# A change to a kernel

A Trainium2 kernel in raw Bass for eight cores. Each change is traced through the code before it is run; then its result is given, and at the end why.

## The reference

~~~python
import math
import jax, jax.numpy as jnp
from jax import lax
import numpy as np
D_MODEL = 2048
BATCH = 4
SEQ = 4096
DEPTH = 1
CHUNK = 64
Q_BLOCK = 128
EPS = 1e-6
NEG_INF = -1e30
ROPE_THETA = 10000.0
MLA_HEADS = 8
Q_LORA = 512
KV_LORA = 256
QK_NOPE = 128
QK_ROPE = 64
V_HEAD = 128
MLA_WIDTH = MLA_HEADS * V_HEAD
FOX_HEADS = 8
FOX_HEAD_DIM = 128
FOX_WIDTH = FOX_HEADS * FOX_HEAD_DIM
MIX_WIDTH = MLA_WIDTH + FOX_WIDTH
IN_SPLITS = (Q_LORA, KV_LORA, QK_ROPE, FOX_WIDTH, FOX_WIDTH, FOX_WIDTH, FOX_HEADS)
IN_DIM = sum(IN_SPLITS)
FFN_HIDDEN = ((8 * D_MODEL // 3 + 255) // 256) * 256
kernel_name = "hybrid_mla_fox_parallel_heads"
def rms_norm(x, g):
    xf = x.astype(jnp.float32)
    y = xf * lax.rsqrt(jnp.mean(xf * xf, axis=-1, keepdims=True) + EPS)
    return y.astype(x.dtype) * g
def apply_rope(x, cos, sin):
    half = x.shape[-1] // 2
    x1, x2 = x[..., :half], x[..., half:]
    return jnp.concatenate([x1 * cos - x2 * sin, x2 * cos + x1 * sin], axis=-1)
def block_attention(q, k, v, scale, causal_unit, log_decay=None):
    B, H, S, _ = q.shape
    dv = v.shape[-1]
    n_blocks = S // Q_BLOCK
    key_unit = jnp.arange(S) // causal_unit
    def one_block(i):
        start = i * Q_BLOCK
        q_i = lax.dynamic_slice_in_dim(q, start, Q_BLOCK, axis=2)
        t = start + jnp.arange(Q_BLOCK)
        s = jnp.einsum('bhqd,bhkd->bhqk', q_i, k).astype(jnp.float32) * scale
        if log_decay is not None:
            c_i = lax.dynamic_slice_in_dim(log_decay, start, Q_BLOCK, axis=2)
            s = s + c_i[..., :, None] - log_decay[..., None, :]
        allowed = key_unit[None, :] <= (t // causal_unit)[:, None]
        s = jnp.where(allowed, s, NEG_INF)
        p = jax.nn.softmax(s, axis=-1).astype(v.dtype)
        return jnp.einsum('bhqk,bhkd->bhqd', p, v)
    out = lax.map(one_block, jnp.arange(n_blocks))
    return out.transpose(1, 2, 0, 3, 4).reshape(B, H, S, dv)
def setup_inputs(seed: int = 0) -> dict:
    key = jax.random.key(seed)
    ks = jax.random.split(key, 20)
    def nrm(k, shape, fan_in):
        return jax.random.normal(k, shape, jnp.float32) * fan_in ** -0.5
    def gain(k, shape):
        return 1.0 + 0.02 * jax.random.normal(k, shape, jnp.float32)
    x = jax.random.normal(ks[0], (BATCH, SEQ, D_MODEL), jnp.float32)
    offset = jax.random.randint(ks[1], (BATCH,), 0, 4096, dtype=jnp.int32)
    positions = (jnp.arange(SEQ, dtype=jnp.int32)[None, :] + offset[:, None]).astype(jnp.int32)
    return {
        "x": x,
        "positions": positions,
        "g_attn_norm": gain(ks[2], (DEPTH, D_MODEL)),
        "w_in": nrm(ks[3], (DEPTH, D_MODEL, IN_DIM), D_MODEL),
        "b_forget": jax.random.uniform(ks[4], (DEPTH, FOX_HEADS), jnp.float32, 1.0, 4.0),
        "g_q_lat": gain(ks[5], (DEPTH, Q_LORA)),
        "w_uq": nrm(ks[6], (DEPTH, Q_LORA, MLA_HEADS * (QK_NOPE + QK_ROPE)), Q_LORA),
        "g_kv_lat": gain(ks[7], (DEPTH, KV_LORA)),
        "w_ukv": nrm(ks[8], (DEPTH, KV_LORA, MLA_HEADS * (QK_NOPE + V_HEAD)), KV_LORA),
        "g_out_mla": gain(ks[9], (DEPTH, MLA_WIDTH)),
        "g_out_fox": gain(ks[10], (DEPTH, FOX_WIDTH)),
        "w_out": nrm(ks[11], (DEPTH, MIX_WIDTH, D_MODEL), MIX_WIDTH),
        "g_ffn_norm": gain(ks[12], (DEPTH, D_MODEL)),
        "w_gate": nrm(ks[13], (DEPTH, D_MODEL, FFN_HIDDEN), D_MODEL),
        "w_up": nrm(ks[14], (DEPTH, D_MODEL, FFN_HIDDEN), D_MODEL),
        "w_down": nrm(ks[15], (DEPTH, FFN_HIDDEN, D_MODEL), FFN_HIDDEN),
        "g_final_norm": gain(ks[16], (D_MODEL,)),
    }
def reference(x, positions, g_attn_norm, w_in, b_forget, g_q_lat, w_uq, g_kv_lat,
              w_ukv, g_out_mla, g_out_fox, w_out, g_ffn_norm, w_gate, w_up, w_down,
              g_final_norm):
    B, S, _ = x.shape
    inv_freq = ROPE_THETA ** (-jnp.arange(0, QK_ROPE, 2, dtype=jnp.float32) / QK_ROPE)
    ang = positions.astype(jnp.float32)[..., None] * inv_freq
    cos = jnp.cos(ang)[:, :, None, :].astype(x.dtype)
    sin = jnp.sin(ang)[:, :, None, :].astype(x.dtype)
    split_idx = list(np.cumsum(IN_SPLITS)[:-1])
    for l in range(DEPTH):
        h = rms_norm(x, g_attn_norm[l])
        proj = h @ w_in[l]
        q_lat, kv_lat, k_rope, fq, fk, fv, f_logit = jnp.split(proj, split_idx, axis=-1)
        q = (rms_norm(q_lat, g_q_lat[l]) @ w_uq[l]).reshape(B, S, MLA_HEADS, QK_NOPE + QK_ROPE)
        q_nope, q_pe = q[..., :QK_NOPE], q[..., QK_NOPE:]
        q_pe = apply_rope(q_pe, cos, sin)
        kv = (rms_norm(kv_lat, g_kv_lat[l]) @ w_ukv[l]).reshape(B, S, MLA_HEADS, QK_NOPE + V_HEAD)
        k_nope, v_mla = kv[..., :QK_NOPE], kv[..., QK_NOPE:]
        k_pe = apply_rope(k_rope[:, :, None, :], cos, sin)
        k_pe = jnp.broadcast_to(k_pe, (B, S, MLA_HEADS, QK_ROPE))
        q_mla = jnp.concatenate([q_nope, q_pe], axis=-1).transpose(0, 2, 1, 3)
        k_mla = jnp.concatenate([k_nope, k_pe], axis=-1).transpose(0, 2, 1, 3)
        v_mla = v_mla.transpose(0, 2, 1, 3)
        o_mla = block_attention(q_mla, k_mla, v_mla, 1.0 / math.sqrt(QK_NOPE + QK_ROPE), CHUNK)
        o_mla = o_mla.transpose(0, 2, 1, 3).reshape(B, S, MLA_WIDTH)
        q_fox = fq.reshape(B, S, FOX_HEADS, FOX_HEAD_DIM).transpose(0, 2, 1, 3)
        k_fox = fk.reshape(B, S, FOX_HEADS, FOX_HEAD_DIM).transpose(0, 2, 1, 3)
        v_fox = fv.reshape(B, S, FOX_HEADS, FOX_HEAD_DIM).transpose(0, 2, 1, 3)
        log_f = jax.nn.log_sigmoid(f_logit.astype(jnp.float32) + b_forget[l].astype(jnp.float32))
        c = jnp.cumsum(log_f.transpose(0, 2, 1), axis=-1)
        o_fox = block_attention(q_fox, k_fox, v_fox, 1.0 / math.sqrt(FOX_HEAD_DIM), 1, c)
        o_fox = o_fox.transpose(0, 2, 1, 3).reshape(B, S, FOX_WIDTH)
        mixed = jnp.concatenate([rms_norm(o_mla, g_out_mla[l]), rms_norm(o_fox, g_out_fox[l])], axis=-1)
        x = x + mixed @ w_out[l]
        h2 = rms_norm(x, g_ffn_norm[l])
        x = x + (jax.nn.silu(h2 @ w_gate[l]) * (h2 @ w_up[l])) @ w_down[l]
    return rms_norm(x, g_final_norm)
~~~

## The kernel

This version passes the check below. Parts that the changes do not touch are left out, as marked.

~~~python
import contextlib
import math
import numpy as np
import concourse.bass as bass
import concourse.mybir as mybir
from concourse.bass_utils import run_bass_kernel_spmd
F32 = mybir.dt.float32
BF16 = mybir.dt.bfloat16
I32 = mybir.dt.int32
U8 = mybir.dt.uint8
AF = mybir.ActivationFunctionType
ALU = mybir.AluOpType
AX = mybir.AxisListType
D = 2048
S = 4096
NB = 32
NO = 16
FF = 5632
NCH = FF // 128
EPS = 1e-6
QSCALE = 1.0 / math.sqrt(192.0)
FSCALE = 1.0 / math.sqrt(128.0)
# ... lines 23 to 28 stand in the diff
    def __init__(self, eng, fn, dma_sem):
        self.eng = eng
        self.fn = fn
        self.deps = []
        self.needed = False
# ... lines 34 to 37 left out
class Prog:
# ... lines 39 to 45 left out
    def op(self, eng, fn, reads=(), writes=(), dma_sem=None):
        o = Op(eng, fn, dma_sem)
        deps = []
        for b in list(reads) + list(writes):
            if b not in self.state:
                self.state[b] = [list(self.inherit.get(_base(b), [])), []]
        for b in reads:
            deps.extend(self.state[b][0])
            if _base(b) == "ps":
                deps.extend(r for r in self.state[b][1] if r.eng != eng)
        for b in writes:
            st = self.state[b]
            deps.extend(st[0])
            deps.extend(st[1])
        seen = set()
        for d in deps:
            if id(d) in seen or d is o:
                continue
# ... lines 64 to 70 stand in the diff
        for b in reads:
            rl = self.state[b][1]
            if dma_sem is None:
                for i_ in range(len(rl)):
                    if rl[i_].eng == eng and rl[i_].dma_sem is None:
                        del rl[i_]
                        break
            rl.append(o)
        for b in writes:
            self.state[b] = [[o], []]
        tag = ("d", dma_sem) if dma_sem is not None else ("e", eng)
        for b in list(reads) + list(writes):
            self.touch.setdefault(_base(b), {})[tag] = o
        if dma_sem is not None:
            self.last_dma[dma_sem] = o
        self.ops[eng].append(o)
        return o
    def emit(self):
        nc = self.nc
        sem_names = set()
        for e in ENGS:
            for o in self.ops[e]:
                if o.dma_sem is not None:
                    sem_names.add("d_" + o.dma_sem)
        sem_names = sorted(sem_names)
        all_names = ["e_" + e for e in ENGS] + sem_names
        with contextlib.ExitStack() as st:
            sems = {n: st.enter_context(nc.semaphore(n)) for n in all_names}
            cnt = {n: 0 for n in all_names}
            for e in ENGS:
                for o in self.ops[e]:
                    if o.dma_sem is not None:
                        n = "d_" + o.dma_sem
# ... lines 104 to 109 left out
            blk = st.enter_context(nc.Block())
            def run(engobj, e):
                waited = {}
                for o in self.ops[e]:
# ... lines 114 to 118 left out
                    for n, v in need.items():
                        if waited.get(n, 0) >= v:
# ... lines 121 to 124 left out
                    if o.dma_sem is not None:
# ... lines 126 to 140 left out
        self.P = P
# ... lines 142 to 155 left out
        off = self.top
# ... lines 157 to 163 left out
        self.P.inherit[name] = inh
# ... lines 165 to 171 left out
    def at(self, name, shape, dt, off):
        self.uid += 1
        name = "%s#%d" % (name, self.uid)
        n = 1
        for s in shape:
            n *= s
        size = n * _DTSZ[dt]
        assert off % 64 == 0 and off + size <= ARENA_BYTES, (name, off, size)
        inh = []
        for (nm, o, s) in self.dead + self.live:
            if o < off + size and off < o + s:
                inh.extend(self.P.touch.get(nm, {}).values())
        self.P.inherit[name] = inh
        self.dead.append((name, off, size))
        v = self.a[:, off:off + size].bitcast(dt)
        if len(shape) == 2:
            v = v.rearrange("p (a b) -> p a b", a=shape[0])
        elif len(shape) == 3:
            v = v.rearrange("p (a b c) -> p a b c", a=shape[0], b=shape[1])
        return name, v
# ... lines 192 to 198 left out
def build_program():
# ... lines 200 to 226 left out
    tri_d = din("c_tri", [128, 128])
    ones_d = din("c_ones", [128, 128])
# ... lines 229 to 233 left out
    def scratch(name, shape, dt=BF16):
        return nc.dram_tensor(name, list(shape), dt, kind="Internal").ap()
    KTM = scratch("s_ktm", [8, 128, S])
    KTF = scratch("s_ktf", [8, 128, S])
    VM = scratch("s_vm", [S, 1024])
    VF = scratch("s_vf", [S, 1024])
    QTN = scratch("s_qtn", [8, 128, S // 2])
    QTP = scratch("s_qtp", [8, 64, S // 2])
    QTF = scratch("s_qtf", [8, 128, S // 2])
# ... lines 243 to 249 stand in the diff
    H2S = scratch("s_h2", [8, 128, 16, 128])
    with contextlib.ExitStack() as es:
        arena_t = es.enter_context(nc.sbuf_tensor("arena", [128, ARENA_BYTES], U8))
        ps_all = es.enter_context(nc.psum_tensor("bank", [128, 4096], F32))[:]
        banks = [ps_all[:, i * 512:(i + 1) * 512] for i in range(8)]
        P = Prog(nc)
        A = Arena(P, arena_t[:])
        BK = [("ps", i) for i in range(8)]
        def bf_bank(i):
            return banks[i][:].bitcast(BF16).rearrange("p (a b) -> p a b", a=8)
        def dma(q, out, in_, reads, writes, sem):
            return P.op(q, lambda e: e.dma_start(out=out, in_=in_), reads=reads, writes=writes, dma_sem=sem)
        def mm(out, lhsT, rhs, start, stop, reads, writes):
            return P.op("pe", lambda e: e.matmul(out, lhsT=lhsT, rhs=rhs, start=start, stop=stop), reads=reads, writes=writes)
        def tr(out, in_, reads, writes):
            return P.op("pe", lambda e: e.transpose(out=out, in_=in_, identity=identb), reads=list(reads) + [k_identb], writes=writes)
        def act(out, in_, func, reads, writes, bias=None, scale=None, accum=None):
            kw = {}
            if bias is not None:
                kw["bias"] = bias
            if scale is not None:
                kw["scale"] = scale
            if accum is not None:
                kw["accum_out"] = accum
            return P.op("act", lambda e: e.activation(out=out, in_=in_, func=func, **kw), reads=reads, writes=writes)
        def amul(out, in_, c, reads, writes):
            return P.op("act", lambda e: e.mul(out=out, in_=in_, mul=c), reads=reads, writes=writes)
        def tcopy(eng, out, in_, reads, writes):
            if eng == "act":
                return P.op("act", lambda e: e.copy(out=out, in_=in_), reads=reads, writes=writes)
            return P.op(eng, lambda e: e.tensor_copy(out=out, in_=in_), reads=reads, writes=writes)
        def tt(eng, out, in0, in1, op, reads, writes):
            return P.op(eng, lambda e: e.tensor_tensor(out=out, in0=in0, in1=in1, op=op), reads=reads, writes=writes)
# ... lines 283 to 288 left out
        def memset(eng, ap, val, writes):
            return P.op(eng, lambda e: e.memset(ap, val), writes=writes)
# ... lines 291 to 294 left out
        k_identf, identf = A.alloc("identf", [128], F32)
# ... lines 296 to 329 left out
        NT = 8
# ... lines 331 to 358 left out
        for ri, (tl, kt) in enumerate(((cosT, k_cos), (sinT, k_sin), (t1, k_t1))):
            for q in range(4):
                dma("act", ROPE[ri][:, q * 1024:(q + 1) * 1024], tl[q * 32:(q + 1) * 32, :], [kt], [("ROPE", ri, q)], "rope")
        rope_keys = [("ROPE", ri, q) for ri in range(3) for q in range(4)]
# ... lines 363 to 374 left out
        off_xs = A.live[-1][1]
        k_sq, sq = A.alloc("sq", [2, 4, 512], BF16)
        off_sq = A.live[-1][1]
# ... lines 378 to 384 left out
        k_cs, cs = A.alloc("cs", [512], F32)
# ... lines 386 to 396 left out
        def nbank():
            b = bkc_[0] % 7
            bkc_[0] += 1
            return b
# ... lines 401 to 555 left out
        for blk in range(1, 4):
# ... lines 557 to 561 left out
        q0 = [lambda: st0.__setitem__("ql", u_ql(0)), lambda: u_Q(0, 0), lambda: u_qln(0, st0["ql"])]
# ... lines 563 to 569 left out
        o_ = off_kl
# ... lines 571 to 576 left out
        kKT, KTb, kV, Vb = [], [], [], []
        for sl in range(2):
            k_, t_ = A.at("KT%d" % sl, [S], BF16, o_ + 57344 + sl * 20608)
            kKT.append(k_)
            KTb.append(t_)
            k_, t_ = A.at("V%d" % sl, [NB, 130], BF16, o_ + 65536 + sl * 20608)
# ... lines 583 to 593 left out
        for sl in range(2):
            memset("dve", Vb[sl][:, :, 128:130], 1.0, [(kV[sl], "ones")])
        o_ = off_h1
        k_bg, biasg = A.at("biasg", [4, NB, 8], F32, o_)
        k_wr, wrel = A.at("wrel", [NO, 8], F32, o_ + 4096)
        k_negc, negc = A.at("negc", [NB, 8], F32, o_ + 4608)
        k_maskF, maskF = A.at("maskF", [2, 2, 128], BF16, o_ + 5632)
        k_maskM, maskM = A.at("maskM", [2, 2, 128], F32, o_ + 7680)
        k_osb, osb = A.at("osb", [2, 4, 129], F32, o_ + 9728)
        k_rcb, rcb = A.at("rcb", [2, 4], F32, o_ + 13888)
        k_of, of32 = A.at("of32", [512], F32, o_ + 14336)
        o_ = off_xs
        k_trif, trif = A.at("trif", [128], F32, o_)
        k_onesf, onesf = A.at("onesf", [128], F32, o_ + 512)
        k_z, z = A.at("z", [NB, 8], F32, o_ + 1024)
        k_l, lpos = A.at("lpos", [NB, 8], F32, o_ + 2048)
        k_tb, tbc = A.at("tbc", [NB, 8], F32, o_ + 3072)
# ... lines 611 to 620 stand in the diff
        tt("dve", z, flog, bfg.unsqueeze(1).broadcast_to([128, NB, 8]), ALU.add, flog_keys + [k_bfg], [k_z])
        ts("dve", z, z, -80.0, None, ALU.max, None, [k_z], [k_z])
        act(lpos, z, AF.Exp, [k_z], [k_l], scale=-1.0)
        act(lpos, lpos, AF.Ln, [k_l, k_oneb], [k_l], bias=oneb, scale=1.0)
# ... lines 625 to 630 left out
        def c_chain1():
# ... lines 632 to 639 left out
            for a in range(1, NO):
                tt("dve", Sx[:, a, :], Sx[:, a - 1, :], psum_[:, a - 1, :], ALU.add, [(k_Sx, a - 1), k_ps], [(k_Sx, a)])
            sxk = [(k_Sx, a) for a in range(NO)]
            for o, view, oview in ((0, own_v, oth_v), (1, oth_v, own_v)):
                dv = g4(dlt[:, o, :].unsqueeze(2).broadcast_to([128, NO, 8]))
                tt("dve", view(pre), oview(tbc), dv, ALU.mult, [k_tb, k_dlt], [(k_pre, o)])
                tt("dve", view(pre), view(pre), g4(Sx), ALU.add, [(k_pre, o)] + sxk, [(k_pre, o)])
# ... lines 647 to 661 stand in the diff
        for f in lu[8:]:
# ... lines 663 to 669 stand in the diff
        k_PT, PT = A.at("PT", [8, 512], BF16, o_ + 36864)
        k_sq2, osq = A.at("osq", [512], F32, o_ + 45056)
        k_obf, obf = A.at("obf", [2, 4, 128], BF16, o_ + 47104)
        o_ = off_sq
# ... lines 674 to 680 stand in the diff
        k_kpeT, kpeT = A.at("kpeT", [S], BF16, o_ + 17408)
        QTs = ((k_Q0, QT0), (k_Q1, QT1))
        dma("sp", gout, g_out.partition_broadcast(128), [], [k_gout], "c12")
# ... lines 684 to 689 stand in the diff
        def head_loads(q, hi):
            if hi >= 16:
                return
            hh = HORD[hi]
            fox = hh >= 8
            h = hh % 8
            sl = hi % 2
            sx = q[0]
            kq, QT = QTs[sl]
            KTsrc, Vsrc, Qsrc = (KTF, VF_v, QTF) if fox else (KTM, VM_v, QTN)
            ktag, vtag, qtag = ("KTF", "VF", "QTF") if fox else ("KTM", "VM", "QTN")
            for i in range(4):
                dma(q, KTb[sl][:, i * 1024:(i + 1) * 1024], KTsrc[h][:, i * 1024:(i + 1) * 1024],
                    [(ktag, h, 2 * i), (ktag, h, 2 * i + 1)], [(kKT[sl], i)], "KT%d_%d%s" % (sl, i, sx))
                dma(q, Vb[sl][:, i * 8:(i + 1) * 8, 0:128], Vsrc[:, i * 8:(i + 1) * 8, h * 128:(h + 1) * 128],
# ... lines 705 to 711 stand in the diff
        head_loads("pool", 1)
# ... lines 713 to 721 stand in the diff
            r = s2c[0] % 4
            s2c[0] += 1
# ... lines 724 to 733 stand in the diff
                mm(banks[b][:, 0:512], wuqp[:, k, o + c * 128:o + (c + 1) * 128], qnt[:, g, k], k == 0, k == 3, [k_wuqp, (k_qnt, g)], [BK[b]])
            dst, kd = ((qa, k_qa), (qb, k_qb))[half]
            stt("dve", dst, banks[b][:, 0:512], QSCALE, cq[:, half], ALU.mult, ALU.mult, [BK[b]] + [(k_cq, half, i) for i in range(4)], [kd])
            if half == 1:
                r = sslot()
                tt("dve", stg[:, r], qa, qb, ALU.add, [k_qa, k_qb], [(k_stg, r)])
                dma("sp", QTP_f[c * 128:(c + 1) * 128, g * 512:(g + 1) * 512], stg[:, r], [(k_stg, r)], [("QTP", c, g)], "stg%d" % r)
        def m_qn(g, h):
# ... lines 742 to 746 left out
            dma("sp", QTN[h][:, g * 512:(g + 1) * 512], stg[:, r], [(k_stg, r)], [("QTN", h, g)], "stg%d" % r)
        def m_kn(t, h):
            b = fbank()
            for k in range(2):
                mm(banks[b][:, 0:512], wkn[:, k, h * 128:(h + 1) * 128], kvn[:, t, k], k == 0, k == 1, [k_wkn, (k_kvn, t)], [BK[b]])
            r = sslot()
            tcopy("dve", stg[:, r], banks[b][:, 0:512], [BK[b]], [(k_stg, r)])
            dma("sp", KTM[h][:, t * 512:(t + 1) * 512], stg[:, r], [(k_stg, r)], [("KTM", h, t)], "stg%d" % r)
        def m_v(t, blk, hf):
            n = t * 4 + blk
            v = n % 2
# ... lines 758 to 767 stand in the diff
                    filler.append((430, lambda t=t, blk=blk, hf=hf: m_v(t, blk, hf)))
            for h in range(8):
# ... lines 770 to 804 stand in the diff
            return [(k_PT, u["pslot"] + j) for j in range(len(u["tys"]))]
        def t_qk(u):
            sl = u["hi"] % 2
            fox = u["hh"] >= 8
            kq, QT = QTs[sl]
            W = 512 - 128 * u["i"]
            q0 = u["g"] * 512 + 128 * u["i"]
            for j, ty in enumerate(u["tys"]):
                n = blk_n(u["m"], ty)
# ... lines 814 to 819 stand in the diff
                       [k_kpeT, (k_kpeT, "z"), (k_QP, sl), (k_QP, sl, "z")], [BK[b]])
# ... lines 821 to 873 stand in the diff
            P.op("dve", lambda e, o=rcb[:, gs].unsqueeze(2), i_=osb[:, gs, :, 128:129]: e.reciprocal(out=o, in_=i_), reads=ok, writes=[(k_rcb, gs)])
            tt("dve", of3, osb[:, gs, :, 0:128], rcb[:, gs].unsqueeze(2).broadcast_to([128, 4, 128]), ALU.mult, ok + [(k_rcb, gs)], [k_of])
            tt("dve", obf[:, gs], of3, gout[:, hh * 128:(hh + 1) * 128].unsqueeze(1).broadcast_to([128, 4, 128]), ALU.mult, [k_of, k_gout], [(k_obf, gs)])
            tt("dve", osq, of32, of32, ALU.mult, [k_of], [k_sq2])
# ... lines 878 to 905 stand in the diff
        def pre_wo():
            for ct in range(4):
                k_, t_ = A.at("wo%d" % ct, [16, 512], BF16, off_kl + ct * 16384 if ct < 3 else off_fk)
                k_wo.append(k_)
                wo.append(t_)
                for q in range(4):
                    dma("pool", t_[:, q * 4:(q + 1) * 4, :], w_out_v[:, q * 4:(q + 1) * 4, ct * 512:(ct + 1) * 512], [], [(k_, q)], ("wkl%d" % q, "wvf%d" % q, "wfk%d" % q, "wfk%d" % (4 + q))[ct])
            for r in range(3):
                k_, t_ = A.at("xr%d" % r, [D], F32, (off_xs, off_xs + 8192, off_sq + 8192)[r])
# ... lines 915 to 921 left out
        def ot_load(gi):
            g = GORD[gi]
            sl = gi % 2
            if gi < 2:
                k_, t_ = A.at("OTg%d" % sl, [16, 512], BF16, off_kl + 57344 + sl * 20608)
                k_OTg.append(k_)
                OTg.append(t_)
            for i in range(2):
                dma("pool", OTg[sl][:, i * 8:(i + 1) * 8, :], OTS_v[:, i * 8:(i + 1) * 8, g * 512:(g + 1) * 512],
                    [("OTS", c, g) for c in range(i * 8, (i + 1) * 8)], [(k_OTg[sl], i)], "OTg%d_%d" % (sl, i))
        gcount = [0]
        fi, credit = 0, 0.0
        U = len(units)
        nfox = sum(1 for u in units if u["hh"] >= 8)
        for step in range(U + 8):
            if step < U:
# ... lines 938 to 946 stand in the diff
            while events and events[0][0] <= step:
                events.pop(0)[1]()
            if step < nfox:
                credit += act_cost(units[step]) - pe_cost(units[step])
                while fi < len(filler) and filler[fi][0] <= credit:
                    credit -= filler[fi][0]
                    filler[fi][1]()
                    fi += 1
            if step == nfox - 9:
                while fi < len(filler):
                    filler[fi][1]()
# ... lines 958 to 964 stand in the diff
        ot_load(1)
        A.release(p1_mark)
        A.release(attn_mark)
        k_ssum, ssum = A.alloc("ssum", [4, 8], F32)
        k_ss2, ss2 = A.alloc("ss2", [NO], F32)
        k_rs2, rs2 = A.alloc("rs2", [NO], F32)
        k_ss3, ss3 = A.alloc("ss3", [NO], F32)
# ... lines 972 to 978 left out
        for o in (off_h1, off_h1 + 4096, off_h1 + 8192, off_h1 + 12288, off_kl + 73856, off_sq + 25600):
            k_, t_ = A.at("wgu", [16, 128], BF16, o)
# ... lines 981 to 985 left out
        def gu_load(c):
            for j, wv in enumerate((w_gate_v, w_up_v)):
                sl = 2 * (c % 3) + j
# ... lines 989 to 1006 left out
        def norm2(bi):
            r, s_ = bi % 3, bi % 2
            xk = [(k_xr[r], ct) for ct in range(4)]
# ... lines 1010 to 1015 left out
        def norm2_tr(bi):
            s_ = bi % 2
            for half in range(2):
                tb = 6 + half
                bv = bf_bank(tb)
# ... lines 1021 to 1030 left out
        for bi in range(NO):
            if bi % 4 == 0:
                g = GORD[bi // 4]
                P.op("dve", lambda e, o=ssum[:, g], i_=ssq_att[:, 4 * g:4 * g + 4].rearrange("p a (q h) -> p (a q) h", q=2): e.tensor_reduce(out=o, in_=i_, axis=AX.X, op=ALU.add),
                     reads=[(k_ssa, g, hh) for hh in range(16)], writes=[(k_ssum, g)])
# ... lines 1036 to 1046 left out
        k_x1, x1 = A.at("x1", [8, D], F32, off_kl)
# ... lines 1048 to 1057 left out
        def ffn_unit(tg, c, tt_):
            sl = 2 * (c % 3)
# ... lines 1060 to 1069 left out
        def down(cs_, i):
            for ct in range(4):
                bk = 6 + dcnt[0] % 2
                dcnt[0] += 1
                for ci, c in enumerate(cs_):
                    ga = (c // 4) % 2
                    mm(banks[bk], aT[:, ga, c % 4, i * 128:(i + 1) * 128], wd[:, c % 8, ct * 512:(ct + 1) * 512], ci == 0, ci == len(cs_) - 1,
                       [(k_aT, ga, c % 4, i // 4), (k_wd, c % 8)], [BK[bk]])
                xs_ = x1[:, i, ct * 512:(ct + 1) * 512]
# ... lines 1079 to 1088 stand in the diff
            for i in range(8):
                dma("sp", x1[:, i, :], X1S[tg * 8 + i], [("X1S", tg * 8 + i)], [(k_x1, i, ct) for ct in range(4)], "xo%d" % i)
        x1_load(0)
        for tg in range(2):
            c0 = tg * NCH
            for g in range(NG):
                for cg in range(4):
# ... lines 1096 to 1101 left out
                    if c == 0:
                        norm2_tr(NO - 1)
                        dma("sp", gfin, g_fin.partition_broadcast(128), [], [k_gfin], "c14")
                if 1 <= g < NG - 1:
                    for i in range(8):
                        down(range(c0 + 4 * g - 4, c0 + 4 * g), i)
            if tg == 0:
                for i in range(8):
                    dma("sp", h2T[:, :, i * 128:(i + 1) * 128], H2S[i], [("H2S", i)], [(k_h2T, i, 0), (k_h2T, i, 1)], "h2l%d" % i)
# ... lines 1111 to 1116 stand in the diff
def own_blocks(par):
    r = []
    for j in range(8):
        r += [4 * j, 4 * j + 3] if par == 0 else [4 * j + 1, 4 * j + 2]
    return r
def key_order(par):
# ... lines 1123 to 1127 left out
def _consts(par):
    ob, tb = own_blocks(par), own_blocks(1 - par)
    p = np.arange(128)
    maskM = np.zeros((128, 2, 2, 128), np.float32)
# ... lines 1132 to 1137 left out
        for ty in range(2):
# ... lines 1139 to 1187 left out
        b, par = c // 2, c % 2
        ob, ko = own_blocks(par), key_order(par)
# ... lines 1190 to 1202 left out
        b, par = c // 2, c % 2
        out[b].reshape(NB, 128, D)[own_blocks(par)] = res.results[c]["out"].reshape(NO, 128, D)
    return out
~~~

## The check

Each version is built for the chip and then run in the instruction-level simulator with its race detector on. The run must end, and the outputs must be finite and agree with the reference within bounds. A version can fail by a data race, a semaphore race, a deadlock, NaN or inf, wrong values, a read of memory that it has not written, or a refusal by the build. The simulator fills memory that was never written with NaN and refuses most reads of bytes that still belong to an earlier tile.

## Change 1, to the kernel above

~~~diff
--- before.py
+++ after.py
@@ -23,6 +23,7 @@
 PI = float(np.pi)
 NEG = -1.0e30
 ARENA_BYTES = 211968
+GROUPED = ("c", "ca", "c2", "c3", "cs", "cq0", "cq1", "pos", "rope", "cb", "cl0", "cl1", "cr0", "cr1", "x0a")
 ENGS = ("pe", "act", "dve", "pool", "sp")
 class Op:
     __slots__ = ("eng", "fn", "deps", "needed", "count", "dma_sem")
@@ -64,7 +65,7 @@
             seen.add(id(d))
             if d.eng == "pe" and eng == "pe" and d.dma_sem is None and dma_sem is None:
                 continue
-            if d.dma_sem is not None:
+            if d.dma_sem is not None and d.dma_sem in GROUPED:
                 d = self.last_dma[d.dma_sem]
             d.needed = True
             o.deps.append(d)
@@ -243,7 +244,7 @@
     OTS = scratch("s_ots", [16, 128, S // 2])
     KPE = scratch("s_kpe", [64, S])
     ROPE = scratch("s_rope", [3, 32, S], F32)
-    CB = scratch("s_cb", [128, 128], F32)
+    CB = scratch("s_cb", [3, 8, NB, 128])
     KVN = scratch("s_kvn", [8, 128, 2, 512])
     QNT = scratch("s_qnt", [4, 128, 4, 512])
     X1S = scratch("s_x1", [NO, 128, D], F32)
@@ -611,10 +612,12 @@
         k_pre, pre = A.at("pre", [NB, 8], F32, o_ + 4096)
         k_ps, psum_ = A.at("pairs", [NO, 8], F32, o_ + 5120)
         k_Sx, Sx = A.at("Sx", [NO, 8], F32, o_ + 5632)
-        k_rel, rel = A.at("rel", [8, NO], F32, o_ + 6144)
-        k_relT, relT = A.at("relT", [128], F32, o_ + 6656)
-        dma("sp", trif, tri_d, [], [k_trif], "c2")
-        dma("sp", onesf, ones_d, [], [k_onesf], "c2")
+        k_dg, dg = A.at("dg", [8, NB], F32, o_ + 6144)
+        k_dgT, dgT = A.at("dgT", [2, 128], F32, o_ + 7168)
+        k_dr, dr = A.at("dr", [2, 128], F32, o_ + 8192)
+        k_dp, dp = A.at("dp", [3, 2, 128], BF16, o_ + 9216)
+        dma("pool", trif, tri_d, [], [k_trif], "c2")
+        dma("pool", onesf, ones_d, [], [k_onesf], "c2")
         dma("pool", maskF, maskF_d.rearrange("p (a b c) -> p a b c", a=2, b=2), [], [k_maskF], "c4")
         dma("sp", maskM, maskM_d.rearrange("p (a b c) -> p a b c", a=2, b=2), [], [k_maskM], "c3")
         flog_keys = [(k_flog, n) for n in range(NB)]
@@ -647,15 +650,24 @@
             tt("dve", negc, negc, pre, ALU.add, [k_negc, (k_pre, 0), (k_pre, 1)], [k_negc])
             for g in range(4):
                 tt("dve", biasg[:, g], negc, Sx[:, 4 * g:4 * g + 1, :].broadcast_to([128, NB, 8]), ALU.subtract, [k_negc] + sxk, [(k_bg, g)])
-                tt("dve", rel[:, :, 4 * g:4 * g + 4], Sx[:, 4 * g:4 * g + 1, :].broadcast_to([128, 4, 8]).rearrange("p i h -> p h i"),
-                   negc[:, 8 * g:8 * g + 4, :].rearrange("p i h -> p h i"), ALU.subtract, [k_negc] + sxk, [(k_rel, g)])
-            act(wrel.rearrange("p a h -> p h a"), rel, AF.Exp, [(k_rel, g) for g in range(4)], [k_wr])
+                tt("dve", dg[:, :, 8 * g:8 * g + 8], negc[:, 8 * g:8 * g + 8, :].rearrange("p i h -> p h i"),
+                   Sx[:, 4 * g:4 * g + 1, :].broadcast_to([128, 8, 8]).rearrange("p i h -> p h i"), ALU.subtract, [k_negc] + sxk, [(k_dg, g)])
+            act(wrel.rearrange("p (g i) h -> p g h i", g=4), dg.rearrange("p h (g o i) -> p g h o i", g=4, o=2)[:, :, :, 0], AF.Exp, [(k_dg, g) for g in range(4)], [k_wr], scale=-1.0)
         def c_chain2():
-            b = nbank()
-            P.op("pe", lambda e: e.transpose(out=banks[b][:, 0:128], in_=rel.rearrange("p h a -> p (h a)"), identity=identf),
-                 reads=[(k_rel, g) for g in range(4)] + [k_identf], writes=[BK[b]])
-            tcopy("dve", relT, banks[b][:, 0:128], [BK[b]], [k_relT])
-            dma("sp", CB, relT, [k_relT], ["CB"], "cb")
+            for j in range(2):
+                b = nbank()
+                P.op("pe", lambda e, b=b, j=j: e.transpose(out=banks[b][:, 0:128], in_=dg[:, 4 * j:4 * j + 4].rearrange("p h n -> p (h n)"), identity=identf),
+                     reads=[(k_dg, g) for g in range(4)] + [k_identf], writes=[BK[b]])
+                tcopy("dve", dgT[:, j], banks[b][:, 0:128], [BK[b]], [(k_dgT, j)])
+            dk = [(k_dgT, 0), (k_dgT, 1)]
+            tcopy("dve", dp[:, 0], dgT, dk, [(k_dp, 0)])
+            tt("dve", dr, dgT, dp[:, 0], ALU.subtract, dk + [(k_dp, 0)], [k_dr])
+            tcopy("dve", dp[:, 1], dr, [k_dr], [(k_dp, 1)])
+            tt("dve", dr, dr, dp[:, 1], ALU.subtract, [k_dr, (k_dp, 1)], [k_dr])
+            tcopy("dve", dp[:, 2], dr, [k_dr], [(k_dp, 2)])
+            for part in range(3):
+                for j in range(2):
+                    dma("sp", CB[part][4 * j:4 * j + 4].rearrange("h n t -> (h n) t"), dp[:, part, j], [(k_dp, part)], [("CB", part, j)], "cb")
         lu[6]()
         lu[7]()
         c_chain1()
@@ -663,7 +675,7 @@
             f()
         c_chain2()
         o_ = off_fk
-        k_cb, cb = A.at("cb", [2, S // 2], F32, o_)
+        k_cl, cl = A.at("cl", [2, S], BF16, o_)
         k_Q1, QT1 = A.at("QT1", [S // 2], BF16, o_ + 16384)
         k_QP, QP = A.at("QP", [2, S // 2], BF16, o_ + 20480)
         k_gout, gout = A.at("gout", [D], F32, o_ + 28672)
@@ -674,7 +686,11 @@
         k_OTh, OTh = A.at("OTh", [2, S // 2], BF16, o_)
         k_stg, stg = A.at("stg", [4, 512], BF16, off_xs)
         k_vs2, vs2 = A.at("vs2", [2, 1024], BF16, off_xs + 4096)
-        k_cq, cq = A.at("cq", [2, 512], F32, off_xs + 8192)
+        kcq, cqb = [], []
+        for r in range(2):
+            k_, t_ = A.at("cq%d" % r, [2, 512], F32, (off_xs + 8192, off_sq + 25600)[r])
+            kcq.append(k_)
+            cqb.append(t_)
         k_qa, qa = A.at("qa", [512], F32, off_xs + 12288)
         k_qb, qb = A.at("qb", [512], F32, off_xs + 14336)
         k_ssa, ssq_att = A.at("ssq_att", [NO, 16], F32, o_ + 16384)
@@ -684,6 +700,8 @@
         memset("dve", kpeT[64:128, :], 0.0, [(k_kpeT, "z")])
         for sl in range(2):
             memset("dve", QP[64:128, sl, :], 0.0, [(k_QP, sl, "z")])
+            memset("dve", QP[0:6, sl, :], 1.0, [(k_QP, sl)])
+            memset("dve", cl[0:6, sl, :], -1.0, [(k_cl, sl)])
         VM_v = VM.rearrange("(n p) c -> p n c", p=128)
         VF_v = VF.rearrange("(n p) c -> p n c", p=128)
         HORD = list(range(8, 16)) + list(range(8))
@@ -705,7 +723,9 @@
                     [(vtag, n) for n in range(i * 8, (i + 1) * 8)], [(kV[sl], i)], "V%d_%d%s" % (sl, i, sx))
             dma(q, QT, Qsrc[h], [(qtag, h, g) for g in range(4)], [kq], "QT%d%s" % (sl, sx))
             if fox:
-                dma(q, cb[:, sl], CB[h * 16:(h + 1) * 16].rearrange("a t -> (a t)").partition_broadcast(128), ["CB"], [(k_cb, sl)], "cbl%d%s" % (sl, sx))
+                ck = [("CB", part, h // 4) for part in range(3)]
+                dma(q, cl[3:6, sl, :], CB[:, h].rearrange("c n t -> c (n t)"), ck, [(k_cl, sl)], "cl%d" % sl)
+                dma(q, QP[0:3, sl, :].rearrange("p (g t) -> p g t", g=4), CB[:, h].rearrange("c (g o i) t -> c g o (i t)", g=4, o=2)[:, :, 0], ck, [(k_QP, sl)], "cr%d" % sl)
             else:
                 dma(q, QP[0:64, sl, :], QTP[h], [("QTP", h // 2, g) for g in range(4)], [(k_QP, sl)], "QP%d%s" % (sl, sx))
         head_loads("pool", 0)
@@ -713,9 +733,7 @@
         dma("pool", kpeT[0:64, :], KPE, [("KPE", t) for t in range(NT)], [k_kpeT], "kpe")
         fb_ = [0]
         def fbank():
-            b = 6 + fb_[0] % 2
-            fb_[0] += 1
-            return b
+            return 3
         QTP_f = QTP.rearrange("h d t -> (h d) t")
         s2c = [0]
         def sslot():
@@ -724,10 +742,12 @@
             return r
         def m_qtab(g):
             t = 2 * g
+            k_cq, cq = kcq[g % 2], cqb[g % 2]
             for j, rows in enumerate(((0, 0, 0, 0), (2, 1, 2, 1))):
                 for i, ri in enumerate(rows):
-                    dma("sp", cq[i * 32:(i + 1) * 32, j], ROPE[ri][:, t * 512:(t + 1) * 512], rope_keys, [(k_cq, j, i)], "cq")
+                    dma("sp", cq[i * 32:(i + 1) * 32, j], ROPE[ri][:, t * 512:(t + 1) * 512], rope_keys, [(k_cq, j, i)], "cq%d" % (g % 2))
         def m_qp(g, c, half):
+            k_cq, cq = kcq[g % 2], cqb[g % 2]
             b = fbank()
             o = half * 512
             for k in range(4):
@@ -758,10 +778,10 @@
             b = fbank()
             for k in range(2):
                 mm(banks[b][:, 0:512], kvn[:, t, k, blk * 128:(blk + 1) * 128], wkv[:, k, hf * 512:(hf + 1) * 512], k == 0, k == 1, [k_wkv, (k_kvn, t)], [BK[b]])
-            tcopy("dve" if hf == 0 else "act", vs2[:, v, hf * 512:(hf + 1) * 512], banks[b][:, 0:512], [BK[b]], [(k_vs2, v, hf)])
+            tcopy("dve", vs2[:, v, hf * 512:(hf + 1) * 512], banks[b][:, 0:512], [BK[b]], [(k_vs2, v, hf)])
             if hf == 1:
                 dma("sp", VM[n * 128:(n + 1) * 128, :], vs2[:, v], [(k_vs2, v, 0), (k_vs2, v, 1)], [("VM", n)], "vs2%d" % v)
-        filler = []
+        filler = [(0, lambda: m_qtab(0))]
         for t in range(NT):
             for blk in range(4):
                 for hf in range(2):
@@ -770,35 +790,81 @@
                 filler.append((430, lambda t=t, h=h: m_kn(t, h)))
             if t % 2 == 0:
                 g = t // 2
-                filler.append((0, lambda g=g: m_qtab(g)))
+                if g < 3:
+                    filler.append((0, lambda g=g: m_qtab(g + 1)))
                 for h in range(8):
                     filler.append((864, lambda g=g, h=h: m_qn(g, h)))
                     filler.append((864, lambda g=g, h=h: m_qp(g, h // 2, h % 2)))
         def blk_n(m, ty):
             return (m // 4) * 8 + ty * 4 + m % 4
+        def head_order(fox):
+            off = {g: [(g, m, 0, False) for m in range(4 * g)] for g in range(4)}
+            dia = {g: [(g, 4 * g + i, i, True) for i in range(4)] for g in range(4)}
+            if fox:
+                r = []
+                for g in (3, 2, 1, 0):
+                    r += off[g] + dia[g]
+                return [(g, m, i, d, (ty,)) for (g, m, i, d) in r for ty in range(2)]
+            r = off[3][:4]
+            for k in range(4):
+                r += [dia[0][k], off[3][4 + k]]
+            for k in range(4):
+                r += [dia[3][k], off[3][8 + k]]
+            r += off[2][:2]
+            for k in range(4):
+                r += [dia[2][k], off[2][2 + k]]
+            r += off[2][6:]
+            for k in range(4):
+                r += [off[1][k], dia[1][k]]
+            return [(g, m, i, d, (0, 1)) for (g, m, i, d) in r]
         units = []
+        oset = [0]
         for hi, hh in enumerate(HORD):
-            for g in (3, 2, 1, 0):
-                ul = [(m, 0) for m in range(4 * g)] + [(4 * g + i, i) for i in range(4)]
-                lst_ = []
-                for (m, i) in ul:
-                    dia = m >= 4 * g
-                    if hh >= 8:
-                        lst_ += [(m, i, dia, (0,)), (m, i, dia, (1,))]
-                    else:
-                        lst_.append((m, i, dia, (0, 1)))
-                for ui, (m, i, dia, tys) in enumerate(lst_):
-                    units.append(dict(hi=hi, hh=hh, g=g, m=m, i=i, dia=dia, tys=tys, first=ui == 0, last=ui == len(lst_) - 1,
-                                      fdia=dia and not lst_[ui - 1][2] if ui else False,
-                                      stops=((i,) if dia and tys[-1] == 1 and i % 2 else (1, 3) if hh >= 8 and not dia and lst_[ui + 1][2] else ())))
-        slot_ = 0
+            fox = hh >= 8
+            ul = [dict(hi=hi, hh=hh, g=g, m=m, i=i, dia=d, tys=tys) for (g, m, i, d, tys) in head_order(fox)]
+            runs = {}
+            for u in ul:
+                rk = (u["g"], fox and u["dia"])
+                if rk not in runs:
+                    runs[rk] = []
+                runs[rk].append(u)
+            if fox:
+                sets = {}
+                for rk in runs:
+                    sets[rk] = oset[0] % 2
+                    oset[0] += 1
+            else:
+                p = oset[0] % 2
+                oset[0] += 1
+                sets = {(3, False): p, (0, False): 1 - p, (2, False): 1 - p, (1, False): p}
+            for rk, rl in runs.items():
+                seen, lastq = set(), {}
+                for u in rl:
+                    u["set"] = sets[rk]
+                    u["starts"] = []
+                    u["stops"] = []
+                    u["rlast"] = u is rl[-1]
+                    for q in range(u["i"], 4):
+                        if q // 2 not in seen:
+                            seen.add(q // 2)
+                            u["starts"].append(q)
+                        lastq[q // 2] = (u, q)
+                for (u, q) in lastq.values():
+                    u["stops"].append(q)
+            units += ul
+        slot_, mslot, pslot = 0, 0, 0
         for u in units:
-            w = len(u["tys"])
-            if w == 2 and slot_ % 2:
+            if u["hh"] >= 8:
+                u["slot"] = slot_ % 3
+                u["pslot"] = pslot % 8
                 slot_ += 1
-            u["slot"] = slot_ % 4
-            u["pslot"] = slot_ % 8
-            slot_ += w
+                pslot += 1
+            else:
+                u["slot"] = 2 * (mslot % 2)
+                mslot += 1
+                pslot += pslot % 2
+                u["pslot"] = pslot % 8
+                pslot += 2
         def bks(u):
             return [BK[u["slot"] + j] for j in range(len(u["tys"]))]
         def pks(u):
@@ -814,6 +880,7 @@
                 b = u["slot"] + j
                 mm(banks[b][:, 0:W], KTb[sl][:, n * 128:(n + 1) * 128], QT[:, q0:q0 + W], True, fox and not u["dia"], [(kKT[sl], n // 8), kq], [BK[b]])
                 if fox and u["dia"]:
+                    mm(banks[b][:, 0:W], cl[0:6, sl, n * 128:(n + 1) * 128], QP[0:6, sl, q0:q0 + W], False, False, [(k_cl, sl), (k_QP, sl)], [BK[b]])
                     mm(banks[b][:, 0:128], identb, maskF[:, u["i"] % 2, ty], False, True, [k_identb, k_maskF], [BK[b]])
                 if not fox:
                     mm(banks[b][:, 0:W], kpeT[:, n * 128:(n + 1) * 128], QP[:, sl, q0:q0 + W], False, True,
@@ -821,53 +888,49 @@
         def t_sm(u):
             fox = u["hh"] >= 8
             h = u["hh"] % 8
-            sl = u["hi"] % 2
             W = 512 - 128 * u["i"]
-            q0 = u["g"] * 512 + 128 * u["i"]
-            nt = len(u["tys"])
             s, p = u["slot"], u["pslot"]
-            par = u["i"] % 2
             if fox:
-                ty = u["tys"][0]
-                n = blk_n(u["m"], ty)
+                n = blk_n(u["m"], u["tys"][0])
                 if u["dia"]:
-                    tt("dve", banks[s][:, 0:W], banks[s][:, 0:W], cb[:, sl, q0:q0 + W], ALU.add, [BK[s], (k_cb, sl)], [BK[s]])
-                act(PT[:, p, 0:W], banks[s][:, 0:W], AF.Exp, [BK[s], (k_bg, u["g"])], [(k_PT, p)], bias=biasg[:, u["g"], n, h:h + 1], scale=1.0)
+                    act(PT[:, p, 0:W], banks[s][:, 0:W], AF.Exp, [BK[s]], [(k_PT, p)])
+                else:
+                    act(PT[:, p, 0:W], banks[s][:, 0:W], AF.Exp, [BK[s], (k_bg, u["g"])], [(k_PT, p)], bias=biasg[:, u["g"], n, h:h + 1], scale=1.0)
             else:
                 sv = ps_all[:, s * 512:(s + 2) * 512].rearrange("p (o q) -> p o q", o=2)
                 if u["dia"]:
-                    tt("dve", sv[:, :, 0:128], sv[:, :, 0:128], maskM[:, par], ALU.add, bks(u) + [k_maskM], bks(u))
+                    tt("dve", sv[:, :, 0:128], sv[:, :, 0:128], maskM[:, u["i"] % 2], ALU.add, bks(u) + [k_maskM], bks(u))
                 act(PT[:, p:p + 2, 0:W], sv[:, :, 0:W], AF.Exp, bks(u), pks(u))
         events = []
-        def obank(q):
-            return 4 + q // 2
         def t_pv(u, step):
             hi, hh, g, i = u["hi"], u["hh"], u["g"], u["i"]
             sl = hi % 2
             fox = hh >= 8
-            gs = gcount[0] % 2
-            two = fox and g > 0
-            if two and u["fdia"]:
-                for j in range(2):
-                    a = 4 * g + 2 * j
-                    tt("dve", osb[:, gs, 2 * j:2 * j + 2, :], banks[4 + j][:, 0:258].rearrange("p (q d) -> p q d", q=2),
-                       wrel[:, a:a + 2, hh - 8:hh - 7].broadcast_to([128, 2, 129]), ALU.mult, [BK[4 + j], k_wr], [(k_osb, gs, j)])
+            ob = 4 + 2 * u["set"]
             for j, ty in enumerate(u["tys"]):
                 n = blk_n(u["m"], ty)
                 for q in range(i, 4):
-                    b = obank(q)
+                    b = ob + q // 2
                     mm(banks[b][:, (q % 2) * 129:(q % 2) * 129 + 129], PT[:, u["pslot"] + j, (q - i) * 128:(q - i + 1) * 128], Vb[sl][:, n, 0:129],
-                       (u["first"] or two and u["fdia"]) and j == 0 and q % 2 == 0, j == len(u["tys"]) - 1 and q in u["stops"],
+                       j == 0 and q in u["starts"], j == len(u["tys"]) - 1 and q in u["stops"],
                        [(k_PT, u["pslot"] + j), (kV[sl], n // 8), (kV[sl], "ones")], [BK[b]])
-            if not u["last"]:
+            if not u["rlast"]:
+                return
+            gs = gcount[0] % 2
+            two = fox and g > 0
+            if two and not u["dia"]:
+                for j in range(2):
+                    a = 4 * g + 2 * j
+                    tt("dve", osb[:, gs, 2 * j:2 * j + 2, :], banks[ob + j][:, 0:258].rearrange("p (q d) -> p q d", q=2),
+                       wrel[:, a:a + 2, hh - 8:hh - 7].broadcast_to([128, 2, 129]), ALU.mult, [BK[ob + j], k_wr], [(k_osb, gs, j)])
                 return
             gcount[0] += 1
             for j in range(2):
-                bv = banks[4 + j][:, 0:258].rearrange("p (q d) -> p q d", q=2)
+                bv = banks[ob + j][:, 0:258].rearrange("p (q d) -> p q d", q=2)
                 if two:
-                    tt("dve", osb[:, gs, 2 * j:2 * j + 2, :], bv, osb[:, gs, 2 * j:2 * j + 2, :], ALU.add, [BK[4 + j], (k_osb, gs, j)], [(k_osb, gs, j)])
+                    tt("dve", osb[:, gs, 2 * j:2 * j + 2, :], bv, osb[:, gs, 2 * j:2 * j + 2, :], ALU.add, [BK[ob + j], (k_osb, gs, j)], [(k_osb, gs, j)])
                 else:
-                    tcopy("dve", osb[:, gs, 2 * j:2 * j + 2, :], bv, [BK[4 + j]], [(k_osb, gs, j)])
+                    tcopy("dve", osb[:, gs, 2 * j:2 * j + 2, :], bv, [BK[ob + j]], [(k_osb, gs, j)])
             ok = [(k_osb, gs, 0), (k_osb, gs, 1)]
             of3 = of32.rearrange("p (q d) -> p q d", q=4)
             os3 = osq.rearrange("p (q d) -> p q d", q=4)
@@ -878,28 +941,31 @@
             P.op("dve", lambda e, o=ssq_att[:, 4 * g:4 * g + 4, hh]: e.tensor_reduce(out=o, in_=os3, axis=AX.X, op=ALU.add),
                  reads=[k_sq2], writes=[(k_ssa, g, hh)])
             def do_tr():
-                b = fbank()
-                bv = bf_bank(b)
-                for q in range(4):
-                    tr(bv[:, q, :], obf[:, gs, q], [(k_obf, gs)], [BK[b]])
-                tcopy("dve", OTh[:, sl, g * 512:(g + 1) * 512], bv[:, 0:4, :].rearrange("p a b -> p (a b)"), [BK[b]], [(k_OTh, sl, g)])
-                dma("sp", OTS[hh][:, g * 512:(g + 1) * 512], OTh[:, sl, g * 512:(g + 1) * 512], [(k_OTh, sl, g)], [("OTS", hh, g)], "OTh%d_%d" % (sl, g))
-            events.append((step + (6 if fox else 4), do_tr))
-            if g == 0:
+                for j in range(2):
+                    b = ob + j
+                    tv = banks[b][:, 320:448].bitcast(BF16).rearrange("p (a d) -> p a d", a=2)
+                    for q in range(2):
+                        tr(tv[:, q, :], obf[:, gs, 2 * j + q], [(k_obf, gs)], [BK[b]])
+                    tcopy("dve", OTh[:, sl, g * 512 + j * 256:g * 512 + (j + 1) * 256], tv.rearrange("p a d -> p (a d)"), [BK[b]], [(k_OTh, sl, g, j)])
+                dma("sp", OTS[hh][:, g * 512:(g + 1) * 512], OTh[:, sl, g * 512:(g + 1) * 512], [(k_OTh, sl, g, 0), (k_OTh, sl, g, 1)], [("OTS", hh, g)], "OTh%d_%d" % (sl, g))
+            events.append((step + (6 if fox else 3), do_tr))
+            ghead[hi] = ghead.get(hi, 0) + 1
+            if ghead[hi] == 4:
                 head_loads("pool", hi + 2)
+        ghead = {}
         def pe_cost(u):
             W = 512 - 128 * u["i"]
             c = 0
             for ty in u["tys"]:
-                c += (W / 2.4 + 3) * (1 if u["hh"] >= 8 else 2) + (W // 128) * 57
+                c += (W / 2.4 + 3) * (1 if u["hh"] >= 8 and not u["dia"] else 2) + (W // 128) * 57
             return c
         def act_cost(u):
             W = 512 - 128 * u["i"]
-            return 240 + 0.833 * W * len(u["tys"])
+            return (260 if u["hh"] >= 8 and not u["dia"] else 170) + 0.85 * W * len(u["tys"])
         w_out_v = w_out.rearrange("(c p) n -> p c n", p=128)
         OTS_v = OTS.rearrange("c d t -> d c t")
         k_wo, wo = [], []
-        GORD = (3, 2, 1, 0)
+        GORD = (3, 0, 2, 1)
         k_OTg, OTg = [], []
         k_xr, xr = [], []
         k_gffn, gffn = None, None
@@ -938,9 +1004,9 @@
                 t_qk(units[step])
                 t_sm(units[step])
             if step == nfox:
-                todo = range(nfox - 4, nfox)
+                todo = range(nfox - 3, nfox)
             else:
-                todo = [step - (4 if step < nfox else 2)]
+                todo = [step - (3 if step < nfox else 2)]
             for v in todo:
                 if 0 <= v < U and (step <= nfox or v >= nfox):
                     t_pv(units[v], step)
@@ -958,7 +1024,7 @@
                     fi += 1
             if step == nfox + 20:
                 pre_wo()
-            if step == U - 16:
+            if step == U - 6:
                 ot_load(0)
         while events:
             events.pop(0)[1]()
@@ -1079,10 +1145,13 @@
                 tt("dve", xs_, banks[bk], xs_, ALU.add, [BK[bk], (k_x1, i, ct)], [(k_x1, i, ct)])
         def final(tg, i):
             bi = tg * 8 + i
-            a = GORD[bi // 4] * 4 + bi % 4
             xk = [(k_x1, i, ct) for ct in range(4)]
             act(sq5, x1[:, i, :], AF.Square, xk, [k_sq5, (k_ss3, bi)], accum=ss3[:, bi:bi + 1])
             rsqrt_mean(ss3[:, bi:bi + 1], (k_ss3, bi), D, rs3[:, bi:bi + 1], (k_rs3, bi), 1)
+        def final2(tg, i):
+            bi = tg * 8 + i
+            a = GORD[bi // 4] * 4 + bi % 4
+            xk = [(k_x1, i, ct) for ct in range(4)]
             stt("dve", x1[:, i, :], x1[:, i, :], rs3[:, bi:bi + 1], gfin, ALU.mult, ALU.mult, xk + [(k_rs3, bi), k_gfin], xk)
             dma("sp", out_d[a * 128:(a + 1) * 128, :], x1[:, i, :], xk, [("out", a)], "xo%d" % i)
         def x1_load(tg):
@@ -1111,6 +1180,9 @@
             for i in range(8):
                 down(range(c0 + NCH - 8, c0 + NCH), i)
                 final(tg, i)
+                if i > 0:
+                    final2(tg, i - 1)
+            final2(tg, 7)
             if tg == 0:
                 x1_load(1)
         return finish()
~~~

### Trace

1. Hunks in order.
 - `GROUPED` and `d.dma_sem in GROUPED`: DMA dependencies on ungrouped semaphores now wait for their own count.
 - `CB` becomes [3, 8, 32, 128] bf16.
 - `rel`/`relT` become `dg`, `dgT`, `dr`, `dp`. `trif` and `onesf` load on pool.
 - `c_chain1` and `c_chain2` build a three-way bf16 split. `cb` becomes `cl`.
 - `cq` is doubled, the second copy at `off_sq + 25600`. Memsets set rows 0:6 of `QP` and `cl`.
 - `head_loads` fills `cl[3:6]` and `QP[0:3]`.
 - `fbank()` is always 3. The `m_qtab` prefetch order and the `m_v` copy engine change.
 - `head_order`, runs, sets and starts are new, and stops are now computed per run. Fox score slots are 0 to 2 and MLA slots are 0 or 2.
 - `t_qk` adds a K=6 matmul. `t_sm` loses its DVE add of `cb`.
 - `t_pv` accumulates in banks `4 + 2*set` and the next one, and `do_tr` transposes into those same banks.
 - `GORD`, the lag of `t_pv` (3), the `ot_load` step and `final2` change.

2. Semaphores. `stg%d` is ungrouped. Its second DMA has `(k_stg, r)` as a read, and the DVE write before it waited for the first DMA through WAR, so one transfer is in flight. The prefetched `cq0`/`cq1` are grouped. `m_qtab(2)` reuses `cq0` at t=2, after every `m_qp(0)`, and its writes depend on those `stt` reads. `cl%d` and `cr%d` lose the queue suffix, but every printed `head_loads` call uses "pool". Closed, except that other users of ungrouped names are left out.

3. Space. `dg` 6144..7168, `dgT` to 8192, `dr` to 9216, `dp` (3*2*128*2 = 1536) to 10752. The area already holds `qb` up to 16384. `cl` is 2*4096*2 = 16384 bytes, exactly what `cb` took, ending at `QT1`. `cq1` takes 25600..29696 and starts where `kpeT` ends (17408 + 8192). `wgu` later takes the same bytes and inherits its accesses. What the left-out allocations keep live there cannot be seen.

4. Fox diagonal algebra. Rows 0:3 hold -1 times `QP`, the three parts of own `dg = negc - Sx`, giving `Sx - negc` of the query. Rows 3:6 hold `cl = dg` of the key times `QP` = 1, giving the key bias. The sum equals the old `cb` plus `biasg`. Does anything overwrite the ones in `QP[3:6]` between fox heads? The fox load writes only `QP[0:3]`, and MLA heads, which write 0:64, all come later. Three bf16 parts carry about 24 bits. The PE operands start at partition 0 on both sides. The view `"c (g o i) t -> c g o (i t)"` at o=0 gives [3, 4, 512], matching the `QP` side. `wrel` uses `scale=-1.0` on own `dg`, the old `rel`. Closed.

5. Score banks. Fox uses 0, 1, 2; filler uses 3. MLA uses pairs 0-1 and 2-3. The filler is flushed at `step == nfox - 9`, before the first MLA unit. Closed.

6. Sets. A fox head has runs (3,F), (3,T), (2,F), (2,T), (1,F), (1,T), (0,T): seven, with `oset` rising once each. Eight heads give indices 0 to 55. The last run, (0,T) of hi=7, is index 55, set 1, so banks 6 and 7. The first MLA head has `p = 56 % 2 = 0`: g=3 on set 0 (banks 4, 5) and `(0, False): 1 - p`, set 1 (banks 6, 7).

7. Starts and stops. `starts` holds the first q of each bank of a run: q=0 and q=2 for i=0. Clearing the whole bank at q=0 lets q=1 overwrite, then add. `stops` marks the last write of each bank: for a diagonal run q=1 at i=1 and q=3 at i=3; for MLA g=3 the last is `off[3][11]`, q=1 and q=3. Interleaved MLA runs sit in different sets. Closed for the matmuls by themselves.

8. `do_tr` writes columns 320:448 of the bank, beyond the 258 used. Can a transpose fall inside an open PV sum of that bank? The Trainium skill's PSUM page says that a PE transpose of 2-byte elements clears the bank's written-bits as `first_mm` does, whatever its flag. Disjoint columns therefore give no protection; only timing does.

9. Fox timing. A run ends at PV step s, and the event fires at s+6. The next run, on the other set, has at least 8 units, so the same set restarts at s+9 or later. Safe inside the fox part.

10. MLA timing, by position in 40 units. g=0 ends at 10, event at 13, g=2 starts at 20 on that set. g=3 ends at 19, event at 22, g=1 starts at 32. g=2 ends at 31, event at 34, the next head's g=3 takes that set at 40. g=1 ends at 39, event at 42, the next head's g=0 takes it at 44. All safe with the offset 3.

11. The boundary. At `step == nfox`, `todo = range(nfox - 3, nfox)` runs the last fox units, including nfox-1 with `rlast`. It is a fox unit, so its event is at nfox+6, with `ob` = 6. MLA PV runs at `step - 2`: step nfox+2 handles unit nfox, and step nfox+6 handles unit nfox+4. `head_order(False)` begins with `off[3][:4]`, units nfox to nfox+3, then `dia[0][0]`, which is unit nfox+4, g=0, set 1, banks 6 and 7.

12. Which comes first within step nfox+6? The loop calls `t_pv(units[v], step)` and then `while events and events[0][0] <= step`. So PE receives `dia[0][0]`'s PV matmuls, with starts at q=0 and q=2 in banks 6 and 7, and afterwards the four transposes into banks 6 and 7. PE writes complete in program order, so this is no race. The transposes clear the bits. The next g=0 unit, `dia[0][1]`, writes q=1, 2, 3 with `start` false, because its bank halves are already in `seen`. Its first matmul per q (ty 0) finds the bit clear and overwrites; ty 1 adds.

13. Effect: for hh=0, g=0, query blocks 1 to 3 lose both key blocks of m=0, in numerator and in column 128, the denominator. Block 0 is complete and survives. The denominator remains positive, since the diagonal unit contributes, so everything stays finite. Block 1 loses two of its four key blocks. This is an order-one error in one of sixteen heads over three of sixteen query blocks per core, carried through `rms_norm` and `w_out`; it is well beyond bf16 rounding.

14. Remaining places. `gs` alternates, and every `do_tr` is emitted before `obf[gs]` is written again (next finalisations at positions 10 and 19). `ot_load(0)` at U-6 reads g=3, whose store for the last head was emitted near position 22 of 40, and its `OTg0` overlays slot 0, last used by hi=14. `final2` only delays the output multiply and keeps `xo%d` per i. All closed.

15. Weighing: no race, space or legality fault is shown. The certain fault on every schedule is the fox-to-MLA boundary: the event offset 6 places `do_tr` one PV after the new sum opened in banks 6 and 7. The forecast is finite but wrong values. What remains uncertain is how the simulator applies the clear, and how tight the bounds are.

Verdict before the run: it gives wrong values (chance of passing: 12 in 100).

### Result

The version produced NaN or inf.

~~~text
NonfiniteError: s_ktm has 65536 nan elements, 50%
~~~

## Why change 1 failed

Another version passed the same check. Against the failing version (the hunks that bear on the fault; one other is left out):

~~~diff
--- before.py
+++ after.py
@@ -720,7 +720,7 @@
                 dma(q, KTb[sl][:, i * 1024:(i + 1) * 1024], KTsrc[h][:, i * 1024:(i + 1) * 1024],
                     [(ktag, h, 2 * i), (ktag, h, 2 * i + 1)], [(kKT[sl], i)], "KT%d_%d%s" % (sl, i, sx))
                 dma(q, Vb[sl][:, i * 8:(i + 1) * 8, 0:128], Vsrc[:, i * 8:(i + 1) * 8, h * 128:(h + 1) * 128],
-                    [(vtag, n) for n in range(i * 8, (i + 1) * 8)], [(kV[sl], i)], "V%d_%d%s" % (sl, i, sx))
+                    [(vtag, n) if fox else (vtag, n, h // 4) for n in range(i * 8, (i + 1) * 8)], [(kV[sl], i)], "V%d_%d%s" % (sl, i, sx))
             dma(q, QT, Qsrc[h], [(qtag, h, g) for g in range(4)], [kq], "QT%d%s" % (sl, sx))
             if fox:
                 ck = [("CB", part, h // 4) for part in range(3)]
@@ -774,27 +774,30 @@
             dma("sp", KTM[h][:, t * 512:(t + 1) * 512], stg[:, r], [(k_stg, r)], [("KTM", h, t)], "stg%d" % r)
         def m_v(t, blk, hf):
             n = t * 4 + blk
-            v = n % 2
+            v = vs2c[0] % 4
+            vs2c[0] += 1
             b = fbank()
             for k in range(2):
                 mm(banks[b][:, 0:512], kvn[:, t, k, blk * 128:(blk + 1) * 128], wkv[:, k, hf * 512:(hf + 1) * 512], k == 0, k == 1, [k_wkv, (k_kvn, t)], [BK[b]])
-            tcopy("dve", vs2[:, v, hf * 512:(hf + 1) * 512], banks[b][:, 0:512], [BK[b]], [(k_vs2, v, hf)])
-            if hf == 1:
-                dma("sp", VM[n * 128:(n + 1) * 128, :], vs2[:, v], [(k_vs2, v, 0), (k_vs2, v, 1)], [("VM", n)], "vs2%d" % v)
+            tcopy("dve", vs2[:, v], banks[b][:, 0:512], [BK[b]], [(k_vs2, v)])
+            dma("sp", VM[n * 128:(n + 1) * 128, hf * 512:(hf + 1) * 512], vs2[:, v], [(k_vs2, v)], [("VM", n, hf)], "vs2%d" % v)
+        vs2c = [0]
         filler = [(0, lambda: m_qtab(0))]
-        for t in range(NT):
-            for blk in range(4):
-                for hf in range(2):
-                    filler.append((430, lambda t=t, blk=blk, hf=hf: m_v(t, blk, hf)))
-            for h in range(8):
-                filler.append((430, lambda t=t, h=h: m_kn(t, h)))
-            if t % 2 == 0:
-                g = t // 2
-                if g < 3:
-                    filler.append((0, lambda g=g: m_qtab(g + 1)))
-                for h in range(8):
+        for g in range(4):
+            if g < 3:
+                filler.append((0, lambda g=g: m_qtab(g + 1)))
+            for c in range(4):
+                for half in range(2):
+                    filler.append((864, lambda g=g, c=c, half=half: m_qp(g, c, half)))
+        for hp in range(4):
+            if hp % 2 == 0:
+                for n in range(NB):
+                    filler.append((430, lambda n=n, hf=hp // 2: m_v(n // 4, n % 4, hf)))
+            for h in (2 * hp, 2 * hp + 1):
+                for t in range(NT):
+                    filler.append((430, lambda t=t, h=h: m_kn(t, h)))
+                for g in range(4):
                     filler.append((864, lambda g=g, h=h: m_qn(g, h)))
-                    filler.append((864, lambda g=g, h=h: m_qp(g, h // 2, h % 2)))
         def blk_n(m, ty):
             return (m // 4) * 8 + ty * 4 + m % 4
         def head_order(fox):
@@ -948,7 +951,7 @@
                         tr(tv[:, q, :], obf[:, gs, 2 * j + q], [(k_obf, gs)], [BK[b]])
                     tcopy("dve", OTh[:, sl, g * 512 + j * 256:g * 512 + (j + 1) * 256], tv.rearrange("p a d -> p (a d)"), [BK[b]], [(k_OTh, sl, g, j)])
                 dma("sp", OTS[hh][:, g * 512:(g + 1) * 512], OTh[:, sl, g * 512:(g + 1) * 512], [(k_OTh, sl, g, 0), (k_OTh, sl, g, 1)], [("OTS", hh, g)], "OTh%d_%d" % (sl, g))
-            events.append((step + (6 if fox else 3), do_tr))
+            events.append((step + (6 if step < nfox else 3), do_tr))
             ghead[hi] = ghead.get(hi, 0) + 1
             if ghead[hi] == 4:
                 head_loads("pool", hi + 2)
@@ -999,6 +1002,7 @@
         fi, credit = 0, 0.0
         U = len(units)
         nfox = sum(1 for u in units if u["hh"] >= 8)
+        extra = (sum(f[0] for f in filler) - sum(act_cost(u) - pe_cost(u) for u in units[:nfox - 12])) / (nfox - 12)
         for step in range(U + 8):
             if step < U:
                 t_qk(units[step])
@@ -1013,7 +1017,7 @@
             while events and events[0][0] <= step:
                 events.pop(0)[1]()
             if step < nfox:
-                credit += act_cost(units[step]) - pe_cost(units[step])
+                credit += act_cost(units[step]) - pe_cost(units[step]) + extra
                 while fi < len(filler) and filler[fi][0] <= credit:
                     credit -= filler[fi][0]
                     filler[fi][1]()
~~~

`Prog.op` orders a read only after writers already recorded, so program order at emission decides. If `("KTM", h, t)` has no writer yet, the load gets no wait for that key.

`head_loads("pool", hi + 2)` for the first MLA head (`hi` 8) is emitted when `hi` 6 ends, at step 562. The forced filler flush comes only at `nfox - 9` = 631. In between, only credit paces the filler, which totals 110,336. The new `act_cost` and `pe_cost` give about 12,900 per fox head, hence about 90,800 before that load. The old ones gave about 17,950, or over 125,000, so the old filler had finished.

Tiles t=0 to 5 cost 82,752; the `m_v` and `m_kn` of t=6 bring it to 89,632; t=7 is not emitted. Chunk i=3 of head 0 spans t=6 and t=7. Half of 128 × 1024 is 65,536 elements, the message's number.

The repair cures it. After all the `m_qp` work the filler goes head by head, `m_v` is split by `hf` with keys `(vtag, n, h // 4)`, and `extra` raises the credit. Head 0 then needs about 48,300 of filler, long done.

By the code, a chip would also load unwritten or stale DRAM: harm.

The trace in hindsight. No step compared the emission of `head_loads` for MLA heads with the filler that writes `KTM`, `VM`, `QTN` and `QTP`. Step 5 quoted the flush at `step == nfox - 9` and closed with "before the first MLA unit", testing banks only. The loads come 69 steps before that flush. Step 1 omitted `pe_cost` and `act_cost` altogether. Their printed constants, the filler costs and 80 units per fox head give the shortfall by hand.

Steps 11 to 13 remain sound on the PSUM page's rule, though not run: the event at `nfox + 6` follows the first `dia[0]` matmuls and clears their bits. The passing version does not have this fault: `6 if step < nfox else 3` puts the event at `nfox + 3`. Step 15's "no race, space or legality fault" left out the unwritten read, which is met first, because the load's NaN appears before any wrong sum.

To carry over. When a change alters the cost estimates that pace background work, total the credit up to the emission of each load that reads its results. A dependency tracker that knows only earlier writers adds no wait for a writer emitted later.
